# A change to a kernel

A Trainium2 kernel in Tile. Each change is traced through the code before it is run; then its result is given, and at the end why.

## The inputs

From the reference program:

~~~python
D_MODEL = 1024
BATCH = 1
SEQ = 1024
DEPTH = 2
GRID_W = 64
CTX_LEN = 256
EPS = 1e-6
D_FF = 4 * D_MODEL
N_MOD = 6
NA_HEADS = 8
NA_HEAD_DIM = D_MODEL // 16
NA_WIDTH = NA_HEADS * NA_HEAD_DIM
NA_KH = 8
NA_KW = 16
LRU_WIDTH = D_MODEL // 2
LRU_HEADS = 8
LRU_BLOCK = LRU_WIDTH // LRU_HEADS
LRU_CONV = 4
LRU_C = 8.0
GLA_HEADS = 4
GLA_DK = D_MODEL // 16
GLA_DV = D_MODEL // 8
GLA_KEY = GLA_HEADS * GLA_DK
GLA_VAL = GLA_HEADS * GLA_DV
GLA_RANK = 16
GLA_TAU = 16.0
GLA_CHUNK = 64
GQA_HEADS = 8
GQA_KV_HEADS = 2
GQA_HEAD_DIM = D_MODEL // 16
GQA_Q = GQA_HEADS * GQA_HEAD_DIM
GQA_KV = GQA_KV_HEADS * GQA_HEAD_DIM
Q_BLOCK = 128
ROPE_THETA = 10000.0
EVEN_IN = 3 * NA_WIDTH + 2 * LRU_WIDTH
EVEN_SPLITS = (NA_WIDTH, 2 * NA_WIDTH, 3 * NA_WIDTH, 3 * NA_WIDTH + LRU_WIDTH)
ODD_IN = 2 * GLA_KEY + 2 * GLA_VAL + 2 * GLA_RANK + GQA_Q + 2 * GQA_KV
kernel_name = 'hybrid_natten_rglru_gla_gqa_prefix'
F32 = jnp.float32
~~~

The reference program's inputs, by name, type and shape:

~~~text
x: float32 [1, 1024, 1024]
c: float32 [1, 1024]
ctx: float32 [1, 256, 1024]
c_ctx: float32 [1024]
norm1_w: float32 [2, 1024]
norm2_w: float32 [2, 1024]
w_mod: float32 [2, 1024, 6144]
b_mod: float32 [2, 6144]
w_ff1: float32 [2, 1024, 4096]
w_ff2: float32 [2, 4096, 1024]
w_in_even: float32 [1, 1024, 2560]
na_rpb: float32 [1, 8, 15, 31]
lru_conv_w: float32 [1, 4, 512]
lru_conv_b: float32 [1, 512]
lru_wa: float32 [1, 2, 8, 64, 64]
lru_ba: float32 [1, 2, 512]
lru_wx: float32 [1, 2, 8, 64, 64]
lru_bx: float32 [1, 2, 512]
lru_lambda: float32 [1, 2, 512]
w_out_even: float32 [1, 1024, 1024]
w_in_odd: float32 [1, 1024, 2336]
gla_wa2: float32 [1, 2, 16, 256]
gla_ba: float32 [1, 2, 256]
gla_norm_w: float32 [1, 128]
gqa_q_norm_w: float32 [1, 64]
gqa_k_norm_w: float32 [1, 64]
w_out_odd: float32 [1, 1024, 1024]
final_norm_w: float32 [1024]
~~~

## The kernel

This version passes the check below. Parts that the changes do not touch are left out, as marked.

~~~python
from contextlib import ExitStack
from itertools import chain
import numpy as np
import concourse.bass as bass
import concourse.tile as tile
from concourse import mybir
from concourse._compat import with_exitstack
F32 = mybir.dt.float32
F32R = mybir.dt.float32r
I32 = mybir.dt.int32
AF = mybir.ActivationFunctionType
OP = mybir.AluOpType
PSUM = bass.MemoryType.PSUM
DRAM = bass.MemoryType.DRAM
D = 1024
NL = 1024
NC = 256
KT = 8
EPS = 1e-6
NEG = -1e30
CH = [(0, 512), (512, 512), (1024, 256)]
R_N1, R_N2, R_FN, R_CW, R_CB, R_BA, R_BX, R_LAM, R_GB, R_GN, R_QN, R_KN, R_END = (
    0, 16, 32, 40, 56, 60, 68, 76, 84, 88, 89, 90, 91)
class Emit:
    def __init__(self, ctx, tc, A, out, dbg):
# ... lines 26 to 28 left out
        self.cp = e(tc.tile_pool(name="const", bufs=1))
        self.sp = e(tc.tile_pool(name="slots", bufs=45))
        self.fp = e(tc.tile_pool(name="stage", bufs=2))
        self.tp = e(tc.tile_pool(name="temps", bufs=6))
        self.yp = e(tc.tile_pool(name="tiny", bufs=8))
        self.pp = e(tc.tile_pool(name="psum", bufs=8, space=PSUM))
        self.dp = e(tc.tile_pool(name="scratch", bufs=1, space=DRAM))
# ... lines 36 to 40 left out
    def mark(self, s):
        if 'mark' in self.dbg:
            self.dbg['mark'](s)
    def nm(self, s):
        self.n += 1
        return f"{s}{self.n}"
    def S(self, shape, dt=F32, name="s"):
        return self.sp.tile(shape, dt, name=self.nm(name), tag="s", padded_shape=None)
    def T(self, shape, dt=F32, name="t"):
        return self.tp.tile(shape, dt, name=self.nm(name), tag="t")
    def Y(self, shape, name="y"):
        return self.yp.tile(shape, F32, name=self.nm(name), tag="y")
    def C(self, shape, dt=F32, name="c"):
        return self.cp.tile(shape, dt, name=self.nm(name))
    def P(self, shape=(128, 512)):
        return self.pp.tile(list(shape), F32, name=self.nm("ps"), tag="ps")
    def w_plan(self, items):
        self.wplan += items
    def w_dma(self, i):
        key, ap, shape = self.wplan[i]
        st = self.fp.tile([128] + list(shape), F32, name=self.nm("wst"), tag="ws")
        self.nc.sync.dma_start(st, ap)
        self.wstate[i] = (st, shape)
    def w_split(self, i):
        st, shape = self.wstate[i]
        hi = self.S([128] + list(shape), F32R, name="whi")
        lo = self.S([128] + list(shape), F32R, name="wlo")
        self.nc.scalar.copy(hi, st)
        self.nc.gpsimd.tensor_tensor(lo, st, hi.bitcast(F32), op=OP.subtract)
        self.wstate[i] = (hi, lo)
    def w_ahead(self, n_split, n_dma):
        end = len(self.wplan)
        while self.wsp < min(end, self.wpos + n_split):
            self.w_load(self.wsp + 1)
            self.w_split(self.wsp)
            self.wsp += 1
        self.w_load(min(self.wsp + n_dma, self.wpos + n_split + n_dma))
    def w_load(self, upto):
        while self.wd < min(len(self.wplan), upto):
            self.w_dma(self.wd)
            self.wd += 1
    def w_take(self, key, n_split=1, n_dma=2):
        assert self.wplan[self.wpos][0] == key, (key, self.wplan[self.wpos][0])
        i = self.wpos
        self.w_ahead(1, 0)
        self.wpos += 1
        self.w_ahead(n_split, n_dma)
        return self.wstate.pop(i)
    def mm3(self, ps, w, u, start, stop):
        t = self.nc.tensor
        t.matmul(ps, w[0], u[0], start=start, stop=False)
        t.matmul(ps, w[0], u[1], start=False, stop=False)
        t.matmul(ps, w[1], u[0], start=False, stop=stop)
    def split(self, hi, lo, src, scale=None):
        if scale is None:
            self.nc.scalar.copy(hi, src)
            self.nc.vector.tensor_tensor(lo, src, hi.bitcast(F32), op=OP.subtract)
        else:
            self.nc.scalar.activation(hi, src, AF.Copy, scale=scale)
            self.nc.vector.scalar_tensor_tensor(lo, src, scale, hi.bitcast(F32),
                                                op0=OP.mult, op1=OP.subtract)
class Act:
    def __init__(self, E, nk, ctx=True):
        self.E, self.t, self.nk = E, {}, nk
    def tile(self, k, c):
        key = (k, c) if c < 2 else (k // 2, 2)
        if key not in self.t:
            shape = [128, 2, 512] if c < 2 else [128, 2, 2, 256]
            self.t[key] = self.E.S(shape, F32R, name="act")
        return self.t[key]
    def part(self, k, c, i):
        t = self.tile(k, c)
        return t[:, i, :] if c < 2 else t[:, k % 2, i, :]
    def both(self, k, c, lo=0, n=None):
        n = n or CH[c][1]
        return self.part(k, c, 0)[:, lo:lo + n], self.part(k, c, 1)[:, lo:lo + n]
class Res:
    def __init__(self, E, nk, ctx=True):
        self.lat = [E.S([128, 1024], name="hl") for _ in range(nk)]
        self.ctx = [E.S([128, 4, 256], name="hc") for _ in range((nk + 3) // 4)] if ctx else None
    def part(self, k, c):
        return self.lat[k][:, c * 512:c * 512 + 512] if c < 2 else self.ctx[k // 4][:, k % 4, :]
def setup(E):
    nc, A = E.nc, E.A
    E.ident = E.C([128, 128], name="ident")
# ... lines 126 to 129 left out
    E.cs = E.C([128, 8, 32], name="cs")
    nc.gpsimd.memset(E.cs, 0.0)
    E.eps = E.C([128, 1], name="eps")
# ... lines 133 to 135 left out
    E.ones = E.C([128, 128], F32R, name="ones")
# ... lines 137 to 141 left out
    E.mod = [E.C([128, 6, 8, 2], name=f"mod{l}") for l in range(2)]
    E.gain = {}
# ... lines 144 to 146 left out
    def put(r, n, ap):
        nc.sync.dma_start(rows[r:r + n, :], ap)
# ... lines 149 to 163 left out
    E.par = E.C([128, R_END], name="par")
    E.bm = E.C([128, 96], name="bm")
    return rows, brow
def params_turn(E, rows, brow):
    nc = E.nc
    ps = E.P()
    nc.tensor.transpose(ps[:, :R_END], rows, E.ident[:R_END, :R_END])
    nc.tensor.transpose(ps[:, 128:224], brow, E.ident[:96, :96])
    nc.vector.tensor_copy(E.par, ps[:, :R_END])
    nc.vector.tensor_copy(E.bm, ps[:, 128:224])
class Mods:
    def __init__(self, E, passes, ahead):
        self.E, self.plan, self.ahead = E, [p + (k,) for p in passes for k in range(KT)], ahead
        self.got, self.n = [], 0
    def load(self, n):
        wm = self.E.A["w_mod"]
        while self.n < min(n, len(self.plan)):
            kind, l, j, k = self.plan[self.n]
            w = self.E.S([128, 1024], name="wm")
# ... lines 183 to 189 left out
            self.n += 1
    def run(self):
        E, nc = self.E, self.E.nc
        for i, (kind, l, j, k) in enumerate(self.plan):
            self.load(i + 1 + self.ahead)
            w, self.got[i] = self.got[i], None
            if k == 0:
                ps = E.P()
            for g in range(4):
                nc.tensor.matmul(ps[32 * g:32 * g + 32, :256], E.cs[:, k, :], w[:, 256 * g:256 * g + 256],
                                 start=k == 0, stop=k == KT - 1)
            del w
            yield
            if k < KT - 1:
                continue
            t = E.T([128, 256])
            nc.scalar.copy(t, ps[:, :256])
            if kind == "b":
                yield
            pt = ps[:, 256:512]
            for f in range(2):
                nc.tensor.transpose(pt[:, f * 128:f * 128 + 128], t[:, f * 128:f * 128 + 128], E.ident)
            if kind == "b":
                yield
            m, bm = E.mod[l], E.bm[:, l * 48:l * 48 + 48].rearrange("p (j c) -> p j c", j=6)
            for f in range(2):
                src = pt[:, f * 128:f * 128 + 128].rearrange("p (g w) -> p g w", w=32)[:, :, 0:2]
                if kind == "b":
                    dst = m[:, j].rearrange("p (g f) v -> p g f v", f=2)[:, :, f]
                    b = bm[:, j].rearrange("p (g f) -> p g f", f=2)[:, :, f:f + 1]
                    nc.vector.tensor_tensor(dst, src, b.to_broadcast([128, 4, 2]), op=OP.add)
                else:
                    for i in range(2):
                        dst = m[:, i, 4 * j:4 * j + 4].rearrange("p (g f) v -> p g f v", f=2)[:, :, f]
                        b = bm[:, i, 4 * j:4 * j + 4].rearrange("p (g f) -> p g f", f=2)[:, :, f:f + 1]
                        nc.vector.tensor_tensor(dst, src[:, 2 * i:2 * i + 2], b.to_broadcast([128, 2, 2]), op=OP.add)
            if kind == "h":
                make_gain(E, l, 0, 4 * j, 4 * j + 4)
            elif j in (1, 4):
                make_gain(E, l, j // 4, 0, 8)
            yield
def make_gain(E, l, which, a, b):
    r, j = ((R_N1, 1), (R_N2, 4))[which]
    if (l, which) not in E.gain:
        E.gain[l, which] = E.C([128, 8, 2], name="gain")
    g = E.gain[l, which]
    for v in range(2):
        E.nc.vector.scalar_tensor_tensor(g[:, a:b, v], E.mod[l][:, j, a:b, v], 1.0,
                                         E.par[:, r + 8 * l + a:r + 8 * l + b], op0=OP.add, op1=OP.mult)
def mod_part(E, src, r, u, k, c, gain, shift, pool=False):
# ... lines 240 to 254 left out
def start(E):
    nc = E.nc
    E.h_d = E.dp.tile([8, 128, 1280], F32, name="h_d")
# ... lines 258 to 261 left out
    rows, brow = params(E)
    m = Mods(E, [("h", 0, 0), ("h", 0, 1)], 0)
    m.load(8)
    mixer0_plan(E)
    E.w_load(2)
    mods = m.run()
    raw = Res(E, 8)
    ss = E.C([128, 10], name="ss")
# ... lines 270 to 293 left out
    params_turn(E, rows, brow)
    m.load(16)
    u = Act(E, 8)
    for half in range(2):
        for _ in range(9):
            next(mods)
        if half == 0:
            E.w_ahead(2, 0)
        drain(pipe([mod_part(E, raw.part(k, c), rb[0][:, c * 512:c * 512 + 512] if c < 2 else rb[1], u, k, c,
                             E.gain[0, 0], E.mod[0][:, 0], False)
                    for c in range(3) for k in range(4 * half, 4 * half + 4)], 1))
# ... lines 305 to 309 left out
def proj_fm(E, w, u, cs, done):
    for c in cs:
        n = CH[c][1]
        ps = E.P()
        for k in range(KT):
            E.mm3(ps[:, :n], (w[0][:, k, :], w[1][:, k, :]), u.both(k, c), k == 0, k == KT - 1)
            if k % 2 and k < KT - 1:
                yield
        g = done(c, n, ps)
        if g is not None:
            E.bg.append(g)
        yield
def col_units(key, ap, c0, n):
    return [((key, i), ap[:, c0 + i * 128:c0 + i * 128 + 128].rearrange("(k p) o -> p k o", p=128), [8, 128])
            for i in range(n)]
def run(g):
    while True:
        try:
            next(g)
        except StopIteration as e:
            return e.value
def tick(E):
    now, E.bg = E.bg, []
    now = [g for g in now if next(g, "end") != "end"]
    E.bg = now + E.bg
def store(E, dst, src, lag=4):
    def g():
        for _ in range(lag):
            yield
        E.nc.sync.dma_start(dst, src)
    E.bg.append(g())
def flush(E):
    while E.bg:
        tick(E)
def pipe(gens, gap):
    live, n, todo = [], 0, list(gens)
    while live or todo:
        if todo and n % gap == 0:
            live.append(todo.pop(0))
        live = [g for g in live if next(g, "end") != "end"]
        n += 1
        yield
def drain(g):
    for _ in g:
        pass
# ... lines 355 to 372 left out
    E.n8 = E.C([128, 8], name="n8")
    E.p4 = E.C([128, 8], name="p4")
    nc.vector.tensor_scalar(E.n8, s, -8.0, None, op0=OP.mult)
    nc.vector.tensor_scalar(E.p4, s, 4.0, None, op0=OP.mult)
    E.gw = []
# ... lines 378 to 388 left out
def lru_tile(E, j, xl, gl, ct, o_d):
# ... lines 390 to 405 left out
    R, I, A, CD = ([E.S(sh, name="lru") for _ in range(2)] for sh in ([128, 1024],) * 3 + ([128, 4, 256],))
# ... lines 407 to 457 left out
def na_bias_setup(E):
    nc = E.nc
    d = E.dp.tile([128, 135], F32, name="rpb_d")
# ... lines 461 to 466 left out
    E.rpb_d = d
    E.m1 = E.C([128, 64], name="m1")
    nc.sync.dma_start(E.m1, E.A["k_na_mask"])
    E.m2 = E.S([128, 640], name="m2")
# ... lines 471 to 501 left out
def na_head_mask(E, hd, i):
    nc, raw, b2 = E.nc, hd["b1"], hd["b2"]
    if i < 2:
        m2 = E.m2.rearrange("p (e c) -> p e c", c=64)[:, 5 * i:5 * i + 5]
        nc.gpsimd.tensor_tensor(b2[:, 5 * i:5 * i + 5], raw[:, 3 + 5 * i:8 + 5 * i], m2, op=OP.add)
    else:
        r = raw[:, 8 * i - 16:8 * i - 8]
        nc.gpsimd.tensor_tensor(r, r, E.m1[:, None, :].to_broadcast([128, 8, 64]), op=OP.add)
NA_T0 = [0, 0, 0, 1, 2, 3, 4, 4]
NA_NT = [4, 4, 5, 5, 5, 5, 4, 4]
NA_E0 = [7, 5, 0, 0, 0, 0, 3, 1]
class AttnUnit:
    def __init__(self, E, qs, pieces, vtiles, soft, groups, o_ps, fin=None):
        self.E, self.qs, self.pieces, self.vtiles, self.soft = E, qs, pieces, vtiles, soft
        self.groups, self.o_ps, self.fin = groups, o_ps, fin
        self.nt = len(vtiles)
        self.nb = (self.nt + 3) // 4
    def scores(self):
        E, nc = self.E, self.E.nc
# ... lines 521 to 533 left out
    def exp(self):
        for i, s in enumerate(self.ss):
            self.E.nc.scalar.activation(s, s, AF.Exp, bias=self.nm, accum_out=self.st[:, 5 + i:6 + i])
    def norm(self):
        nc, st = self.E.nc, self.st
        if len(self.ss) > 1:
            nc.vector.tensor_tensor(st[:, 5:6], st[:, 5:6], st[:, 6:7], op=OP.add)
        nc.vector.reciprocal(st[:, 7:8], st[:, 5:6])
        for s, n in zip(self.ss, self.groups):
            nc.gpsimd.tensor_tensor(s, s, st[:, 7:8].to_broadcast([128, n]), op=OP.mult)
        self.cols = [s[:, o:o + 128] for s, n in zip(self.ss, self.groups) for o in range(0, n, 128)]
        self.pts = []
    def turn(self, b):
        E, nc = self.E, self.E.nc
        m = min(4, self.nt - 4 * b)
        ps = E.P()
        for t in range(m):
            nc.tensor.transpose(ps[:, t * 128:t * 128 + 128], self.cols[4 * b + t], E.ident)
        pt = E.S([128, m, 2, 128], F32R, name="pt")
        src = ps[:, :m * 128].rearrange("p (t q) -> p t q", q=128)
        nc.scalar.copy(pt[:, :, 0], src)
        nc.vector.tensor_tensor(pt[:, :, 1], src, pt.bitcast(F32)[:, :, 0], op=OP.subtract)
        self.pts.append(pt)
    def values(self):
        o_ps = self.o_ps()
        for t in range(self.nt):
            self.E.nc.tensor.matmul(o_ps, self.vtiles[t], self.pts[t // 4][:, t % 4].rearrange("p a q -> p (a q)"),
                                    start=t == 0, stop=t == self.nt - 1, skip_group_check=True)
def run_attention(E, units, fill=None, lag=3):
    live = [None] * (lag + 3)
    later = []
    units = iter(units)
    while True:
        live = [next(units, None)] + live[:-1]
        if not any(live) and not later:
            return
# ... lines 570 to 572 left out
        if a:
            a.norm()
        if u:
            u.nm = u.nm()
# ... lines 577 to 587 left out
        tick(E)
        if fill is not None:
            next(fill, None)
def attn_out(E, ps, parity, dst, flip=False):
    nc = E.nc
# ... lines 593 to 606 left out
    def __init__(self, E):
        self.E, self.ps = E, None
    def part(self, i):
        def f():
            if self.ps is None:
                self.ps = self.E.P()
            return self.ps[:, i * 256:i * 256 + 256]
        return f
# ... lines 615 to 623 left out
    def soft(pss, ss, st):
        (pa, pb), (s,) = pss, ss
        nc.vector.tensor_tensor_reduce(out=s[:, :na], in0=pa[:, :na], in1=bias[:, :na], scale=1.0, scalar=NEG,
                                       op0=OP.add, op1=OP.max, accum_out=st[:, 0:1])
        nc.vector.tensor_scalar(s[:, na + 256:], pb[:, 256:512], 1.0, None, op0=OP.mult, op1=OP.max,
                                accum_out=st[:, 2:3])
        nc.vector.tensor_tensor_reduce(out=s[:, na:na + 256], in0=pb[:, :256], in1=bias[:, na:], scale=1.0,
                                       scalar=st[:, 0:1], op0=OP.add, op1=OP.max, accum_out=st[:, 1:2])
        def neg():
            nc.vector.tensor_scalar(st[:, 3:4], st[:, 1:2], st[:, 2:3], -1.0, op0=OP.max, op1=OP.mult)
            return st[:, 3:4]
        return neg
    vt = [hd["v"][:, t] for t in range(t0, t0 + nt)] + [hd["x"][:, 3, i * 128:i * 128 + 128] for i in range(2)]
    return AttnUnit(E, q, keys, vt, soft, [na + 512], o_ps, fin)
def na_ctx_unit(E, m, hd, o_ps, fin):
    nc = E.nc
    q = tuple(hd["x"][:, i, m * 128:m * 128 + 128] for i in range(2))
    def soft(pss, ss, st):
        nc.vector.tensor_scalar(ss[0], pss[0][:, :256], 1.0, None, op0=OP.mult, op1=OP.max, accum_out=st[:, 2:3])
        def neg():
            nc.vector.tensor_scalar(st[:, 3:4], st[:, 2:3], -1.0, None, op0=OP.mult)
            return st[:, 3:4]
        return neg
    vt = [hd["x"][:, 3, i * 128:i * 128 + 128] for i in range(2)]
    return AttnUnit(E, q, [[hd["x"][:, 2]]], vt, soft, [256], o_ps, fin)
def na_attention(E, qk_d, v_d, O, head, fill=None):
    heads = {0: head}
    for i in range(4):
        na_head_mask(E, heads[0], i)
    ol = {}
    def head_units(h):
# ... lines 655 to 658 left out
        def fin(pair, m):
            def f():
                rows = slice(par * 64, par * 64 + 64)
                if m < 8:
                    attn_out(E, pair.ps, par, ol[j][0][rows, (m - 1) * 128:(m + 1) * 128], True)
                else:
                    attn_out(E, pair.ps, par, ol[j][1][rows, :])
                return lambda: rest(m)
            return f
        def rest(m):
            if par == 1 and m in (3, 7, 9):
                c = (3, 7, 9).index(m)
                src = ol[j][0][:, c * 512:c * 512 + 512] if c < 2 else ol[j][1]
                E.split(O.part(j, c, 0), O.part(j, c, 1), src)
        for m in range(8):
            if m == 2 and h + 1 < 8:
                heads[h + 1] = na_head_load(E, h + 1, qk_d, v_d)
            if m >= 4 and h + 1 < 8:
                na_head_mask(E, heads[h + 1], m - 4)
            if m % 2 == 0:
                pair = Pair(E)
            yield na_unit(E, h, m, hd, pair.part(m % 2), fin(pair, m) if m % 2 else None)
        pair = Pair(E)
        for m in range(2):
            yield na_ctx_unit(E, m, hd, pair.part(m), fin(pair, 9) if m else None)
    run_attention(E, (g for h in range(8) for g in head_units(h)), fill)
def mixer0_plan(E):
    wi = E.A["w_in_even"][0]
    for nm, c0, j in M0_ORDER:
        if nm == "v":
            for i in range(2):
                E.w_plan([((nm, j, i), wi[i * 512:(i + 1) * 512, c0:c0 + 256].rearrange("(k p) o -> p k o", p=128),
                           [4, 256])])
        else:
            E.w_plan([((nm, j), wi[:, c0:c0 + 128].rearrange("(k p) o -> p k o", p=128), [8, 128])])
    out_plan(E, E.A["w_out_even"][0], 4, 0, (0, 2, 1))
M0_ORDER = ([(nm, c0 + j * 128, j) for j in range(4) for nm, c0 in (("x", 1536), ("g", 2048))]
            + [("v", 1024, 0), ("v", 1280, 1)]
            + [(nm, c0 + j * 128, j) for j in range(4) for nm, c0 in (("q", 0), ("k", 512))])
def mixer0(E, u, st):
    nc = E.nc
    o_d = [E.dp.tile([4, 128, 2, n], F32, name=E.nm("o_d")) for _, n in CH]
    qk_d = [[E.dp.tile([2, 128, 1280], F32, name=E.nm("qk_d")) for _ in range(4)] for _ in range(2)]
    v_d = E.dp.tile([2, 10, 128, 512], F32, name="v_d")
    xg = {}
    E.lrus = []
    def step_lru(n=1):
        for _ in range(n):
            while E.lrus and next(E.lrus[0], "end") == "end":
                E.lrus.pop(0)
    def sink(nm, j):
        if nm == "x":
            xg[j] = [E.S([128, 1024], name="xl"), None, E.S([128, 4, 256], name="ct")]
        elif nm == "g":
            xg[j][1] = E.S([128, 1024], name="gl")
        def done(c, n, ps):
            if nm in "xg":
                i = "xg".index(nm)
                dst = xg[j][i][:, c * 512:c * 512 + 512] if c < 2 else xg[j][2][:, i]
                if nm == "x":
                    nc.scalar.copy(dst, ps[:, :n])
                else:
                    nc.scalar.activation(dst, ps[:, :n], AF.Gelu_apprx_tanh)
            else:
                t = E.S([128, 2, n], F32R, name="qks")
                hi, lo, src = t[:, 0], t[:, 1], ps[:, :n]
                if nm == "q" and c < 2:
                    hi, lo = (a.rearrange("p (r q) -> p r q", q=64)[:, :, ::-1] for a in (hi, lo))
                    src = src.rearrange("p (r q) -> p r q", q=64)
                E.split(hi, lo, src, 0.125 if nm == "q" else None)
                store(E, qk_d["qk".index(nm)][j][:, :, CH[c][0]:CH[c][0] + n].rearrange("i p t -> p i t"),
                      t.bitcast(F32))
        return done
    first = [E.w_take(M0_ORDER[i][::2], 1 - i, 2) for i in range(2)]
    acc = {}
    for half in range(2):
        for c in range(3):
            n = CH[c][1]
            for k in range(4 * half, 4 * half + 4):
                for i in range(2):
                    if k == 0:
                        acc[i, c] = E.P()
                    E.mm3(acc[i, c][:, :n], (first[i][0][:, k], first[i][1][:, k]), u.both(k, c), k == 0, k == KT - 1)
        next(st, None)
    for i, (nm, _, j) in enumerate(M0_ORDER[:2]):
        done = sink(nm, j)
        for c in range(3):
            done(c, CH[c][1], acc.pop((i, c)))
    del first
    next(st, None)
    lru_setup(E)
    na_bias_setup(E)
    E.lrus.append(lru_tile(E, 0, *xg.pop(0), o_d))
    def values(half):
        wv = [E.w_take(("v", half, i)) for i in range(2)]
        for t in range(10):
            c, o = (t // 4, (t % 4) * 128) if t < 8 else (2, (t - 8) * 128)
            ps = E.P()
            for k in range(KT):
                E.mm3(ps[:, :256], u.both(k, c, o, 128), (wv[k // 4][0][:, k % 4], wv[k // 4][1][:, k % 4]),
                      k == 0, k == KT - 1)
                if k == 3:
                    yield
            st = E.T([128, 4, 2, 64], F32R, name="vs")
            E.split(st[:, :, 0], st[:, :, 1], ps[:, :256].rearrange("p (h v) -> p h v", v=64))
            store(E, v_d[half, t], st.bitcast(F32).rearrange("p h i v -> p (h i v)"))
            yield
    for nm, c0, j in M0_ORDER[2:]:
        for i, _ in enumerate(values(j) if nm == "v" else proj_fm(E, E.w_take((nm, j), 2, 2), u, range(3), sink(nm, j))):
            tick(E)
            step_lru(i % 2)
        if nm == "g":
            E.lrus.append(lru_tile(E, j, *xg.pop(j), o_d))
        if (nm, j) == ("q", 3):
            head = na_head_load(E, 0, qk_d, v_d)
    while E.lrus:
        step_lru()
        tick(E)
    E.mark('na')
    O = Act(E, 4)
    def load(t, c):
        for k in range(4) if c < 2 else (0, 2):
            nc.sync.dma_start(t.tile(k, c).bitcast(F32),
                              o_d[c][k] if c < 2 else o_d[c][k:k + 2].rearrange("k p i t -> p k i t"))
    res = []
    def rest():
        mods = Mods(E, [("b", 0, j) for j in (2, 3, 4, 5)] + [("b", 1, 0), ("b", 1, 1)], 3).run()
        for _ in range(11):
            next(mods)
            yield
        for _ in out_early(E, 0, (0, 2, 1), load):
            next(mods, None)
            yield
        flush(E)
        res.append(load_res(E))
        while next(mods, "end") != "end":
            yield
    fill = rest()
    na_attention(E, qk_d, v_d, O, head, fill)
    drain(fill)
    return O, res[0]
def load_res(E, ctx=True):
    h = Res(E, 8, ctx)
    nc = E.nc
    for k in range(8):
        nc.sync.dma_start(h.lat[k], E.h_d[k, :, 0:1024])
    if ctx:
        for i in range(2):
            nc.sync.dma_start(h.ctx[i], E.h_d[i * 4:i * 4 + 4, :, 1024:1280].rearrange("k p t -> p k t"))
    return h
def twice(g):
    while next(g, "end") != "end":
        next(g, None)
        yield
def step(g, n=1):
    for _ in range(n):
        if g is not None:
            next(g, None)
def out_plan(E, w, early, late, cs):
    for k0, keys in ((early, [("we", c) for c in cs]), (late, ["wo"])):
        rows = w[k0 * 128:(k0 + 4) * 128].rearrange("(k p) o -> p k o", p=128)
        for key in keys:
            E.w_plan([((key, i), rows[:, :, i * 256:i * 256 + 256], [4, 256]) for i in range(4)])
def out_early(E, l, cs, load):
    nc = E.nc
    gate = E.mod[l][:, 2]
    def put(ps, both, n, c, m, v):
        nc.scalar.activation(both[:, 1], ps[:, :m], AF.Copy, scale=gate[:, n, v:v + 1])
        yield
        nc.gpsimd.tensor_tensor(both[:, 0], both[:, 0], both[:, 1], op=OP.add)
        yield
        yield
        nc.sync.dma_start(E.h_d[n, :, CH[c][0]:CH[c][0] + m], both[:, 0])
    for c in cs:
        m = CH[c][1]
        v = 0 if c < 2 else 1
        O = Act(E, 4)
        load(O, c)
        for n in range(8):
            if n % 2 == 0:
                w = E.w_take((("we", c), n // 2), 1, 1)
            both = E.S([128, 2, m], name="he")
            nc.sync.dma_start(both[:, 0], E.h_d[n, :, CH[c][0]:CH[c][0] + m])
            yield
            ps = E.P()
            o = n % 2 * 128
            for k in range(4):
                E.mm3(ps[:, :m], (w[0][:, k, o:o + 128], w[1][:, k, o:o + 128]), O.both(k, c), k == 0, k == 3)
            E.bg.append(put(ps, both, n, c, m, v))
            yield
def out_proj(E, l, O, h, c, W, fill=None):
    nc = E.nc
    gate = E.mod[l][:, 2]
    v = 0 if c < 2 else 1
    m = CH[c][1]
    for n in range(8):
        if n // 2 not in W:
            W[n // 2] = E.w_take(("wo", n // 2), 1, 2)
        w, o = W[n // 2], n % 2 * 128
        ps = E.P()
        for k in range(4):
            E.mm3(ps[:, :m], (w[0][:, k, o:o + 128], w[1][:, k, o:o + 128]), O.both(k, c), k == 0, k == 3)
            if k == 1:
                step(fill, 2)
        nc.vector.scalar_tensor_tensor(h.part(n, c), ps[:, :m], gate[:, n, v:v + 1], h.part(n, c),
                                       op0=OP.mult, op1=OP.add)
        step(fill, 2)
def rms_bcast(E, tiles, n, ones, inv, lag=3):
    nc = E.nc
    acc = None
    for t in tiles:
        q = E.T([128, n])
        nc.scalar.activation(q, t, AF.Square)
        if acc is None:
            acc = q
        else:
            nc.vector.tensor_tensor(acc, acc, q, op=OP.add)
        yield
    sq = E.S([128, 2, n], F32R, name="sq")
    E.split(sq[:, 0], sq[:, 1], acc)
    for _ in range(lag):
        yield
    ps = E.P()
    for i in range(2):
        nc.tensor.matmul(ps[:, :n], ones, sq[:, i], start=i == 0, stop=i == 1)
    yield
    r = E.T([128, n])
    nc.scalar.activation(r, ps[:, :n], AF.Sqrt, bias=E.eps, scale=inv)
    nc.vector.reciprocal(r, r)
    yield
    return r
def norm_mod(E, h, u, c, gain, shift):
    n = CH[c][1]
    r = yield from rms_bcast(E, [h.part(k, c) for k in range(KT)], n, E.ones, 1.0 / D, 6)
    yield from pipe([mod_part(E, h.part(k, c), r, u, k, c, gain, shift) for k in range(KT)], 1)
def ff_ops(cs, G=2, lead=False):
    ops = []
    n = 32 // G
    for g in range(n):
        for c in cs:
            ops.append((1, g, c))
            prev = (g, cs[cs.index(c) - 1]) if c != cs[0] else (g - 1, cs[-1])
            if prev[0] >= 0:
                ops.append((2,) + prev)
    ops.append((2, n - 1, cs[-1]))
    if lead:
        a, b = cs
        ops = [(1, 0, a), (1, 1, a), (2, 0, a), (1, 0, b), (2, 1, a), (1, 1, b), (2, 0, b),
               (1, 2, a), (2, 1, b)] + [o for o in ops if o[1] > 1 and o != (1, 2, a)]
    if len(cs) == 3:
        a, b, c = cs
        g, h = n - 2, n - 1
        ops = [o for o in ops if o[1] < g and o != (2, g - 1, c)] + [
            (1, g, a), (2, g - 1, c), (1, g, b), (2, g, a), (1, h, a), (2, g, b), (1, h, b), (2, h, a),
            (1, g, c), (1, h, c), (2, h, b), (2, g, c), (2, h, c)]
    return ops
def ff_plan(E, l, ops, G=2):
    w1, w2 = E.A["w_ff1"][l], E.A["w_ff2"][l]
    seen = set()
    for kind, g, _ in ops:
        if (kind, g) in seen:
            continue
        seen.add((kind, g))
        for i in range(g * G, g * G + G):
            if kind == 1:
                ap, shape = w1[:, i * 128:(i + 1) * 128].rearrange("(k p) o -> p k o", p=128), [8, 128]
            else:
                ap, shape = w2[i * 128:(i + 1) * 128, :], [1024]
            E.w_plan([((f"w{kind}", l, i), ap, shape)])
def ff(E, l, u, h, ops, G=2, fill=None, after=None):
    nc = E.nc
    gate = E.mod[l][:, 5]
    hid, W = {}, {}
    fills = [fill] if fill is not None else []
    left = {}
    for o in ops:
        left[o[2]] = left.get(o[2], 0) + (o[0] == 2)
    pace = 3
    def tick(n):
        for _ in range(n):
            while fills and next(fills[0], "end") == "end":
                fills.pop(0)
    def ff1(g, c):
        n = CH[c][1]
        for i in range(G):
            w = W[1, g][i]
            ps = E.P()
            for k in range(KT):
                E.mm3(ps[:, :n], (w[0][:, k], w[1][:, k]), u.both(k, c), k == 0, k == KT - 1)
            r = E.T([128, n])
            nc.scalar.activation(r, ps[:, :n], AF.Relu)
            nc.gpsimd.tensor_tensor(r, r, r, op=OP.mult)
            t = (E.S if c < 2 else E.T)([128, 2, n], F32R, name="hid")
            E.split(t[:, 0], t[:, 1], r)
            hid[g, c, i] = t
            tick(2 * pace + 1 if c < 2 else pace)
    def ff2(g, c):
        n = CH[c][1]
        v = 0 if c < 2 else 1
        for o in range(8):
            ps = E.P()
            for i in range(G):
                w, t = W[2, g][i], hid[g, c, i]
                E.mm3(ps[:, :n], (w[0][:, o * 128:o * 128 + 128], w[1][:, o * 128:o * 128 + 128]),
                      (t[:, 0], t[:, 1]), i == 0, i == G - 1)
            nc.vector.scalar_tensor_tensor(h.part(o, c), ps[:, :n], gate[:, o, v:v + 1], h.part(o, c),
                                           op0=OP.mult, op1=OP.add)
            if o % 2:
                tick(pace + 1 if c < 2 else 1)
        for i in range(G):
            del hid[g, c, i]
    last = {o[:2]: i for i, o in enumerate(ops)}
    def need(i):
        if i < len(ops) and ops[i][:2] not in W:
            kind, g, _ = ops[i]
            E.w_ahead(G, 0)
            W[kind, g] = [E.w_take((f"w{kind}", l, g * G + j), 0, 0) for j in range(G)]
            E.w_load(E.wpos + 2)
    need(0)
    for i, (kind, g, c) in enumerate(ops):
        need(i + 1)
        if i + 4 > len(ops):
            E.w_ahead(i + 4 - len(ops), 2)
        (ff1, ff2)[kind - 1](g, c)
        if last[kind, g] == i:
            del W[kind, g]
        left[c] -= kind == 2
        if kind == 2 and left[c] == 0 and after is not None:
            fills.append(after(c))
            pace = 1
    return fills
O_GQ, O_GK, O_GV, O_GG, O_LR, O_Q, O_K, O_V = 0, 256, 512, 1024, 1536, 1568, 2080, 2208
def gqa_setup(E):
    nc = E.nc
    b = E.T([128, 128])
    nc.vector.memset(b, 0.0)
    for h in range(2):
        nc.vector.memset(b[h * 64:h * 64 + 64, h * 64:h * 64 + 64], 1.0)
    E.blk = E.C([128, 128], F32R, name="blk")
    nc.vector.tensor_copy(E.blk, b)
def head_norm(E, ps, n, w, c, cosin, put):
    nc = E.nc
    f = E.S([128, n], name="hf")
    nc.scalar.copy(f, ps[:, :n])
    r = yield from rms_bcast(E, [f], n, E.blk, 1.0 / 64, 6)
    nc.vector.scalar_tensor_tensor(f, f, w, r, op0=OP.mult, op1=OP.mult)
    if cosin is not None:
        cos, sin = (t[:, c * 512:c * 512 + 512] for t in cosin)
        g = E.S([128, n], name="hg")
        nc.vector.stream_shuffle(g, f, [(i + 16) % 32 for i in range(32)])
        nc.gpsimd.tensor_tensor(f, f, cos, op=OP.mult)
        nc.gpsimd.tensor_tensor(g, g, sin, op=OP.mult)
        yield
        yield
        nc.vector.tensor_tensor(f, f, g, op=OP.add)
    put(f)
    yield
def gqa_unit(E, q, kl, kc, vl, vc, m, o_ps, fin):
    nc = E.nc
    qs = tuple(t[:, m * 128:m * 128 + 128] for t in q)
    pieces = [[kl[:, 0:512]], [kl[:, 512:1024]], [kc]]
    def soft(pss, ss, st):
        for i in range(3):
            n = 512 if i < 2 else 256
            dst = ss[0][:, i * 512:i * 512 + 512] if i < 2 else ss[1]
            nc.vector.tensor_scalar(dst, pss[i][:, :n], 1.0, None, op0=OP.mult, op1=OP.max,
                                    accum_out=st[:, i:i + 1])
        nc.vector.tensor_tensor(st[:, 3:4], st[:, 0:1], st[:, 1:2], op=OP.max)
        def neg():
            nc.vector.tensor_scalar(st[:, 4:5], st[:, 3:4], st[:, 2:3], -1.0, op0=OP.max, op1=OP.mult)
            return st[:, 4:5]
        return neg
    vt = [vl[:, t] for t in range(8)] + [vc[:, t] for t in range(2)]
    return AttnUnit(E, qs, pieces, vt, soft, [1024, 256], o_ps, fin)
def gqa_load(E, q_d, h):
    j, o = h // 2, (h % 2) * 64
    q = []
    for i in range(2):
        t = E.S([128, 1024], F32R, name="qst")
        for z in range(2):
            E.nc.sync.dma_start(t.bitcast(F32)[z * 64:z * 64 + 64], q_d[j][i, o:o + 64, :])
        q.append(t)
    return q
def gqa_attention(E, q_d, q0, kl, kc, vl, vc, O, fill=None):
    heads = {0: q0}
    ol = {}
    def units():
        for h in range(8):
            j, par, g = h // 2, h % 2, h // 4
            if par == 0:
                ol[j] = E.S([128, 1024], name="ol")
            q = heads.pop(h)
            for m in range(8):
                if m == 2 and h + 1 < 8:
                    heads[h + 1] = gqa_load(E, q_d, h + 1)
                if m % 2 == 0:
                    pair = Pair(E)
                yield gqa_unit(E, q, kl[g], kc[g], vl[g], vc[g], m, pair.part(m % 2),
                               fin(pair, m, j, par) if m % 2 else None)
    def fin(pair, m, j, par):
        def f():
            attn_out(E, pair.ps, par, ol[j][par * 64:par * 64 + 64, (m - 1) * 128:(m + 1) * 128])
            return lambda: rest(m, j, par)
        return f
    def rest(m, j, par):
        if par == 1 and m % 4 == 3:
            c = m // 4
            E.split(O.part(j, c, 0), O.part(j, c, 1), ol[j][:, c * 512:c * 512 + 512])
    run_attention(E, units(), fill)
def gla_dir(E, d, j, R):
    nc = E.nc
    b = E.par[:, R_GB + d * 2 + j:R_GB + d * 2 + j + 1]
    gl, el = E.S([128, 1024], name="gl"), E.S([128, 1024], name="el")
    if d == 0:
        R["cx"] = E.S([128, 4, 256], name="cx")
    gc, ec = R["cx"][:, 2 * d], R["cx"][:, 2 * d + 1]
    part = lambda t, tc, c: t[:, c * 512:c * 512 + 512] if c < 2 else tc
# ... lines 1076 to 1121 left out
    for _ in range(3):
# ... lines 1123 to 1157 left out
    order = ([8, 9] + list(range(8))) if d == 0 else ([9, 8] + list(range(7, -1, -1)))
    yield from pipe([batch(order[:2]), batch(order[2:6]), batch(order[6:])], 2)
    nc.gpsimd.tensor_tensor(ss, ss, dec[:, 0, 0:8, None].to_broadcast([128, 8, 128]), op=OP.mult)
    R["ss", d] = ss
    yield
def gla_out(E, c, head, R):
# ... lines 1164 to 1193 left out
    nc.scalar.copy(f, po)
    r = yield from rms_bcast(E, [f], 512, E.ones, 1.0 / 128, 5)
    nc.vector.scalar_tensor_tensor(f, f, E.par[:, R_GN:R_GN + 1], r, op0=OP.mult, op1=OP.mult)
    nc.gpsimd.tensor_tensor(f, f, sg, op=OP.mult)
# ... lines 1198 to 1208 left out
    def unit(key, c0, n=128):
        E.w_plan([(key, wi[:, c0:c0 + n].rearrange("(k p) o -> p k o", p=128), [8, n])])
    def values(j):
        for i in range(2):
            c0 = O_GV + j * 256
            E.w_plan([(("gv", j, i), wi[i * 512:i * 512 + 512, c0:c0 + 256].rearrange("(k p) o -> p k o", p=128),
                       [4, 256])])
# ... lines 1216 to 1222 left out
def mixer1(E, u, norms):
# ... lines 1224 to 1228 left out
    q_d = [E.dp.tile([2, 128, 1024], F32, name=E.nm("q_d")) for _ in range(4)]
    k_d = E.dp.tile([2, 128, 1280], F32, name="k_d")
    sg_d = E.dp.tile([4, 128, 1024], F32, name="sg_d")
    o_d = E.dp.tile([2, 4, 128, 2, 512], F32, name="go_d")
    wq, wk = E.par[:, R_QN:R_QN + 1], E.par[:, R_KN:R_KN + 1]
    def spill(dst, c, n, scale=None):
        def put(f):
            t = E.S([128, 2, n], F32R, name="qkst")
            E.split(t[:, 0], t[:, 1], f, scale)
            store(E, dst[:, :, CH[c][0]:CH[c][0] + n].rearrange("i p t -> p i t"), t.bitcast(F32))
        return put
    def k_done(c, n, ps):
        return head_norm(E, ps, n, wk, c, cosin if c < 2 else None, spill(k_d, c, n))
    v_d = E.dp.tile([2, 128, 10, 128], F32, name="gv_d")
# ... lines 1243 to 1257 left out
    def q_done(j):
        return lambda c, n, ps: head_norm(E, ps, n, wq, c, cosin, spill(q_d[j], c, n, 0.125))
    def drive(main, side=None, per=1):
        for _ in main:
            tick(E)
            step(side, per)
    def g_done(j):
        def f(c, n, ps):
            t = E.T([128, n])
            nc.scalar.activation(t, ps[:, :n], AF.Silu)
            store(E, sg_d[j, :, c * 512:c * 512 + 512], t)
        return f
    def ev(dst, cdst=None):
        def f(c, n, ps):
            nc.scalar.copy(dst[:, c * 512:c * 512 + 512] if c < 2 else cdst, ps[:, :n])
        return f
    def norm_steps():
        while norms:
            if next(norms[0], "end") == "end":
                norms.pop(0)
            yield
    R = {"sg_d": sg_d, "o_d": o_d, "kg": {}, "qg": {}, "kgc": {}, "v": {}}
    mx = E.S([128, 4, 256], name="glac")
    vt = []
    wlr = E.S([128, 8, 32], name="wlr")
    nc.sync.dma_start(wlr, E.A["w_in_odd"][0, :, O_LR:O_LR + 32].rearrange("(k p) o -> p k o", p=128))
    wt = E.S([128, 1024], name="glaw")
    R["lr"], R["lrc"] = E.S([128, 1024], name="lr"), mx[:, 0]
    R["wa2"] = wt[:, 0:512].rearrange("p (d o) -> p d o", d=2)
    R["tri"] = wt[:, 512:768].rearrange("p (d t) -> p d t", d=2)
    R["ones"] = wt[:, 768:896]
    nc.gpsimd.memset(wt[:, 0:512], 0.0)
    nc.gpsimd.memset(R["ones"], 1.0)
    for d in range(2):
        for g in range(4):
            nc.sync.dma_start(R["wa2"][32 * g + d * 16:32 * g + d * 16 + 16, d], E.A["gla_wa2"][0, d])
    nc.sync.dma_start(R["tri"], E.A["k_tri"])
    R["qg"][0] = E.S([128, 1024], name="qg")
    dones = [v_done, g_done(0), g_done(1), ev(R["qg"][0])]
    ws = [E.w_take(key, M1_FIRST - 1 - i, 0) for i, key in enumerate(M1_ORDER[:M1_FIRST])]
    E.w_load(E.wpos + 2)
    side = norm_steps()
    for c in (0, 2, 1):
        for i in range(M1_FIRST):
            if i == 0 or c < 2:
                drive(proj_fm(E, ws[i], u, [c], dones[i]), side, 2)
        while len(norms) > (0, 0, 1)[c]:
            step(side)
    del ws
    def low_rank():
        for c in range(3):
            n = CH[c][1]
            ps = E.P()
            for k in range(KT):
                g = k % 4
                for i in range(2):
                    nc.tensor.matmul(ps[32 * g:32 * g + 32, :n], wlr[:, k], u.part(k, c, i).bitcast(F32),
                                     start=k < 4 and i == 0, stop=k >= 4 and i == 1)
            nc.scalar.copy(R["lr"][:, c * 512:c * 512 + 512] if c < 2 else R["lrc"], ps[:, :n])
            yield
    def values(j):
        if j == 0:
            vt.extend(E.S([128, 2, 512], name="vtok") for _ in range(5))
            R["v"].update({t: vt[t // 2][:, t % 2] for t in range(10)})
        wv = [E.w_take(("gv", j, i)) for i in range(2)]
        for t in (8, 9, 0, 1, 2, 3, 4, 5, 6, 7):
            c, o = (t // 4, (t % 4) * 128) if t < 8 else (2, (t - 8) * 128)
            ps = E.P()
            for k in range(KT):
                E.mm3(ps[:, :256], u.both(k, c, o, 128), (wv[k // 4][0][:, k % 4], wv[k // 4][1][:, k % 4]),
                      k == 0, k == KT - 1)
                if k == 3:
                    yield
            nc.scalar.copy(R["v"][t][:, j * 256:j * 256 + 256], ps[:, :256])
            yield
    cut = M1_ORDER.index(("gv", 1))
    def unit(nm, j):
        if nm == "gv":
            return values(j)
        if nm == "lr":
            return low_rank()
        w = E.w_take((nm, j), 2 if (nm, j) in M1_ORDER[:cut] else 1)
        if nm == "gk":
            R["kg"][j], R["kgc"][j] = E.S([128, 1024], name="kg"), mx[:, 1 + j]
            return proj_fm(E, w, u, (2, 0, 1), ev(R["kg"][j], R["kgc"][j]))
        if nm == "gq":
            R["qg"][j] = E.S([128, 1024], name="qg")
            return proj_fm(E, w, u, range(2), ev(R["qg"][j]))
        if nm == "k":
            return proj_fm(E, w, u, range(3), k_done)
        return proj_fm(E, w, u, range(2), (q_done if nm == "q" else g_done)(j))
    for nm, j in M1_ORDER[M1_FIRST:cut]:
        drive(unit(nm, j))
    E.mark('gla')
    ready = set()
    def gla():
        for j in range(2):
            while j and not ready:
                yield
            yield from pipe([gla_dir(E, d, j, R) for d in range(2)], 2)
            if j == 0:
                R["att"] = E.S([128, 2, 4, 128], name="att")
                nc.gpsimd.memset(R["att"], 0.0)
            yield from pipe([gla_out(E, c, 2 * j + h, R) for h in range(2) for c in range(2)], 3)
    side = gla()
    for nm, j in M1_ORDER[cut:]:
        drive(unit(nm, j), side, 1 + (nm == "gg"))
        if nm == "gq":
            ready.add(1)
    E.mark('gqa')
    O = Act(E, 4)
    kl, vl = [], []
    kc = E.S([128, 4, 256], F32R, name="kc")
    for g in range(2):
        kl.append(E.S([128, 1024], F32R, name="kl"))
        vl.append(E.S([128, 8, 128], F32R, name="vl"))
        nc.sync.dma_start(vl[g].bitcast(F32), v_d[g, :, 0:8])
        nc.sync.dma_start(kc.bitcast(F32)[:, 2 + g], v_d[g, :, 8:10].rearrange("p t v -> p (t v)"))
        for i in range(2):
            nc.sync.dma_start(kl[g].bitcast(F32)[i * 64:i * 64 + 64], k_d[i, g * 64:g * 64 + 64, 0:1024])
            nc.sync.dma_start(kc.bitcast(F32)[i * 64:i * 64 + 64, g], k_d[i, g * 64:g * 64 + 64, 1024:1280])
    q0 = gqa_load(E, q_d, 0)
    for _ in range(8):
        step(side)
        tick(E)
    res = []
    def load(t, c):
        for k in range(4):
            nc.sync.dma_start(t.tile(k, c).bitcast(F32), o_d[c, k])
    def rest():
        mods = Mods(E, [("b", 1, j) for j in (2, 3, 4, 5)], 2).run()
        yield from twice(side)
        for _ in range(11):
            next(mods)
            yield
        for _ in out_early(E, 1, (0, 1), load):
            next(mods, None)
            yield
        flush(E)
        res.append(load_res(E, False))
        while next(mods, "end") != "end":
            yield
    fill = rest()
    gqa_attention(E, q_d, q0, kl, [kc[:, g] for g in range(2)], vl,
                  [kc[:, 2 + g].rearrange("p (t v) -> p t v", t=2) for g in range(2)], O, fill)
    drain(fill)
    return O, res[0]
def final(E, h, c, fw):
    nc = E.nc
    for i in range(4):
        t0 = c * 512 + i * 128
        st = E.Y([128, 8], name="fst")
        pss = []
        for b in range(2):
            ps = E.P()
            for k in range(4):
                nc.tensor.transpose(ps[:, k * 128:k * 128 + 128],
                                    h.lat[b * 4 + k][:, t0:t0 + 128], E.ident)
            q = E.T([128, 512])
            nc.scalar.activation(q, ps, AF.Square, accum_out=st[:, b:b + 1])
            pss.append(ps)
            yield
        nc.vector.tensor_tensor(st[:, 2:3], st[:, 0:1], st[:, 1:2], op=OP.add)
        nc.scalar.activation(st[:, 3:4], st[:, 2:3], AF.Sqrt, bias=E.eps, scale=1.0 / D)
        nc.vector.reciprocal(st[:, 4:5], st[:, 3:4])
        o = E.S([128, 1024], name="o")
        for b in range(2):
            nc.vector.scalar_tensor_tensor(o[:, b * 512:b * 512 + 512], pss[b], st[:, 4:5],
                                           fw[:, b * 512:b * 512 + 512], op0=OP.mult, op1=OP.mult)
        nc.sync.dma_start(E.out[0, t0:t0 + 128], o)
        yield
@with_exitstack
def kernel_body(ctx: ExitStack, tc: tile.TileContext, A, out, dbg=None, upto=99):
    E = Emit(ctx, tc, A, out, dbg)
    nc = E.nc
    def dump(h, ctxp=True):
        for k in range(8):
            nc.sync.dma_start(dbg["dbg"][k, :, 0:1024], h.lat[k])
        if ctxp:
            for i in range(2):
                nc.sync.dma_start(dbg["dbg"][i * 4:i * 4 + 4, :, 1024:1280].rearrange("k p t -> p k t"), h.ctx[i])
    E.mark('setup')
    setup(E)
    st = start(E)
    u = next(st)
    E.mark('mixer0')
    O, h0 = mixer0(E, u, st)
    del u
    if upto == 1:
        for k in range(8):
            for c in range(3):
                t = E.T([128, CH[c][1]])
                nc.vector.tensor_tensor(t, O.part(k, c, 0).bitcast(F32), O.part(k, c, 1).bitcast(F32), op=OP.add)
                nc.sync.dma_start(dbg["dbg"][k, :, CH[c][0]:CH[c][0] + CH[c][1]], t)
        return
    E.mark('out0')
    ops0 = ff_ops([0, 2, 1])
    ff_plan(E, 0, ops0)
    mixer1_plan(E)
    u = Act(E, 8)
    norm = [norm_mod(E, h0, u, c, E.gain[0, 1], E.mod[0][:, 3]) for c in range(3)]
    W = {}
    out_proj(E, 0, O, h0, 0, W)
    out_proj(E, 0, O, h0, 2, W, norm[0])
    out_proj(E, 0, O, h0, 1, W, chain(norm[0], norm[2]))
    drain(chain(norm[0], norm[2]))
    del O, W
    if upto == 2:
        return dump(h0)
    E.mark('ff0')
    u1 = Act(E, 8)
    def norm1(c):
        yield from norm_mod(E, h0, u1, c, E.gain[1, 0], E.mod[1][:, 0])
        for k in range(8 if c < 2 else 0):
            nc.sync.dma_start(E.h_d[k, :, c * 512:c * 512 + 512], h0.part(k, c))
    fills = ff(E, 0, u, h0, ops0, fill=norm[1], after=norm1)
    del u
    if upto == 3:
        return dump(h0)
    E.mark('mixer1')
    O, h = mixer1(E, u1, fills)
    if upto == 5:
        for k in range(8):
            for c in range(2):
                t = E.T([128, CH[c][1]])
                nc.vector.tensor_tensor(t, O.part(k, c, 0).bitcast(F32), O.part(k, c, 1).bitcast(F32), op=OP.add)
                nc.sync.dma_start(dbg["dbg"][k, :, CH[c][0]:CH[c][0] + CH[c][1]], t)
        return
    E.mark('out1')
    ops1 = ff_ops([0, 1], lead=True)
    ff_plan(E, 1, ops1)
    u = Act(E, 8)
    norm = [norm_mod(E, h, u, c, E.gain[1, 1], E.mod[1][:, 3]) for c in range(2)]
    W = {}
    out_proj(E, 1, O, h, 0, W)
    out_proj(E, 1, O, h, 1, W, norm[0])
    drain(norm[0])
    del O, W
    if upto == 6:
        return dump(h, False)
    E.mark('ff1')
    fw = E.S([128, 1024], name="fw")
    nc.sync.dma_start(fw, E.A["final_norm_w"].rearrange("(o f) -> o f", o=1).to_broadcast([128, 1024]))
    fills = ff(E, 1, u, h, ops1, fill=norm[1], after=lambda c: final(E, h, c, fw))
    E.mark('final')
    for f in fills:
        drain(f)
def na_masks():
    qc = np.arange(64)
    st = np.clip(qc - 8, 0, 48)
    c = np.arange(64)
    ok = (c[None] >= st[:, None]) & (c[None] < st[:, None] + 16)
    m = np.where(ok, 0.0, NEG).astype(np.float32)
    m1 = np.concatenate([m[::-1], m[::-1]], 0)
    m2 = np.repeat(m1[:, None, :], 10, 1)
    m2[:64, 8:] = NEG
    m2[64:, 0] = NEG
    m2[64:, 9] = NEG
    return np.ascontiguousarray(m1), np.ascontiguousarray(m2.reshape(128, 640))
def constants():
    m1, m2 = na_masks()
    p = np.arange(128)
    pos = np.where((p % 64 < 32)[:, None], (np.arange(1024) // 64)[None], (np.arange(1024) % 64)[None]).astype(np.float32)
    inv = np.float32(10000.0) ** (-(np.arange(16, dtype=np.float32)) / np.float32(16))
    ang = (pos * inv[p % 16][:, None]).astype(np.float32)
    sin = np.sin(ang) * np.where(p % 32 < 16, -1.0, 1.0).astype(np.float32)[:, None]
    rope = np.stack([np.cos(ang), sin], 1).astype(np.float32)
    tri = np.stack([p[:, None] <= p[None], p[:, None] >= p[None]], 1).astype(np.float32)
    return {"k_rope": rope, "k_tri": tri, "k_ident": np.eye(128, dtype=np.float32), "k_na_mask": m1, "k_na_mask2": m2}
_INS = ["x", "c", "ctx", "c_ctx", "norm1_w", "norm2_w", "w_mod", "b_mod", "w_ff1", "w_ff2", "w_in_even", "na_rpb",
        "lru_conv_w", "lru_conv_b", "lru_wa", "lru_ba", "lru_wx", "lru_bx", "lru_lambda", "w_out_even", "w_in_odd",
        "gla_wa2", "gla_ba", "gla_norm_w", "gqa_q_norm_w", "gqa_k_norm_w", "w_out_odd", "final_norm_w"]
def kernel(**inputs):
    import concourse.bacc as bacc
    from concourse.bass_utils import run_bass_kernel_spmd
    nc = bacc.Bacc("TRN2", target_bir_lowering=False, num_devices=1)
    arrays, A = {}, {}
    for name, a in [(n, inputs[n]) for n in _INS] + list(constants().items()):
        a = np.ascontiguousarray(a)
        arrays[f"in_{name}"] = a
        A[name] = nc.dram_tensor(f"in_{name}", a.shape, mybir.dt.from_np(a.dtype), kind="ExternalInput").ap()
    out = nc.dram_tensor("out_0", (1, NL, D), F32, kind="ExternalOutput").ap()
    with tile.TileContext(nc) as tc:
        kernel_body(tc, A, out)
    r = run_bass_kernel_spmd(nc, [arrays], core_ids=[0])
    return r.results[0]["out_0"]
~~~

## The check

Each version is built for the chip and then run in the instruction-level simulator with its race detector on. The run must end, and the outputs must be finite and agree with the reference within bounds. A version can fail by a data race, a semaphore race, a deadlock, NaN or inf, wrong values, a read of memory that it has not written, or a refusal by the build. The simulator fills memory that was never written with NaN and refuses most reads of bytes that still belong to an earlier tile. Tile gives a tile its slot at its first write; tiles of one tag take their slots in the order in which the code first writes them, while other ready work may be reordered; a deadlock over slots is found when the kernel is built. The race detector takes semaphore waits and drains, with what follows from them, as order. Queue order serves between TensorE's matmuls and transposes, except in the row-tile case below; on another engine it does not order a compute instruction's write after an earlier compute instruction's read, whatever the distance. It also counts as data races, when nothing orders them, two engines on one PSUM bank and 32-partition quadrant, reads included; two matmuls from different row tiles of one tiling mode into one bank and quadrant; and two Pool instructions in which different Q7 cores both read or both write the same 16 partitions, the cores being counted from each operand's start partition. A wait on an engine's compute instruction covers its earlier compute instructions. Most reads of SBUF or PSUM bytes last written under another tensor's name are refused, padding included.

## Change 1, to the kernel above

~~~diff
--- before.py
+++ after.py
@@ -782,7 +782,7 @@
                               o_d[c][k] if c < 2 else o_d[c][k:k + 2].rearrange("k p i t -> p k i t"))
     res = []
     def rest():
-        mods = Mods(E, [("b", 0, j) for j in (2, 3, 4, 5)] + [("b", 1, 0), ("b", 1, 1)], 3).run()
+        mods = Mods(E, [("b", 0, j) for j in (2, 3, 4)], 2).run()
         for _ in range(11):
             next(mods)
             yield
@@ -925,7 +925,7 @@
             else:
                 ap, shape = w2[i * 128:(i + 1) * 128, :], [1024]
             E.w_plan([((f"w{kind}", l, i), ap, shape)])
-def ff(E, l, u, h, ops, G=2, fill=None, after=None):
+def ff(E, l, u, h, ops, G=2, fill=None, after=None, slow=None):
     nc = E.nc
     gate = E.mod[l][:, 5]
     hid, W = {}, {}
@@ -952,6 +952,8 @@
             E.split(t[:, 0], t[:, 1], r)
             hid[g, c, i] = t
             tick(2 * pace + 1 if c < 2 else pace)
+            if c < 2:
+                step(slow)
     def ff2(g, c):
         n = CH[c][1]
         v = 0 if c < 2 else 1
@@ -1385,18 +1387,12 @@
         for k in range(4):
             nc.sync.dma_start(t.tile(k, c).bitcast(F32), o_d[c, k])
     def rest():
-        mods = Mods(E, [("b", 1, j) for j in (2, 3, 4, 5)], 2).run()
         yield from twice(side)
-        for _ in range(11):
-            next(mods)
+        for _ in range(5):
             yield
-        for _ in out_early(E, 1, (0, 1), load):
-            next(mods, None)
-            yield
+        yield from out_early(E, 1, (0, 1), load)
         flush(E)
         res.append(load_res(E, False))
-        while next(mods, "end") != "end":
-            yield
     fill = rest()
     gqa_attention(E, q_d, q0, kl, [kc[:, g] for g in range(2)], vl,
                   [kc[:, 2 + g].rearrange("p (t v) -> p t v", t=2) for g in range(2)], O, fill)
@@ -1470,7 +1466,11 @@
         yield from norm_mod(E, h0, u1, c, E.gain[1, 0], E.mod[1][:, 0])
         for k in range(8 if c < 2 else 0):
             nc.sync.dma_start(E.h_d[k, :, c * 512:c * 512 + 512], h0.part(k, c))
-    fills = ff(E, 0, u, h0, ops0, fill=norm[1], after=norm1)
+    mods = Mods(E, [("b", 0, 5)] + [("b", 1, j) for j in range(6)], 1).run()
+    for _ in range(11):
+        next(mods)
+    fills = ff(E, 0, u, h0, ops0, fill=norm[1], after=norm1, slow=mods)
+    drain(mods)
     del u
     if upto == 3:
         return dump(h0)
~~~

### Trace

1. The diff, hunk by hunk.
 - mixer0 `rest`: modulation list cut from six items to (0,2), (0,3), (0,4); ahead 3 to 2. Touches "s" slots (`wm`), one "ps" bank, one "t" tile, `E.mod`, `E.gain`.
 - `ff` gains `slow=None`.
 - `ff1`: one `step(slow)` after each tile when c < 2.
 - mixer1 `rest`: `Mods` removed; 11 yields become 5; `out_early` runs without interleaving; the last mods loop goes.
 - `kernel_body`: new `Mods` with (0,5) and (1,0)..(1,5), ahead 1, advanced 11 times, passed as `slow`, drained after `ff`.

2. Does each modulation part exist before it is read? For kind "b", each of eight `k` trips yields once. The trip with k = 7 then resumes: copy and yield (9th), transposes and yield (10th), adds, gain and yield (11th). One item is 11 calls.
 - In mixer0, 11 calls finish (0,2) before `gate = E.mod[l][:, 2]` is used. `out_early` has 3·8·2 = 48 yields, enough for the other 22 calls, which make `mod[0][:,3]` and `gain[0,1]`; `drain(fill)` also runs first.
 - The 11 calls in `kernel_body` finish (0,5), the gate that `ff2` reads.
 - (1,0) and (1,1) need 22 slow steps. `norm1` is a generator, so `E.gain[1, 0]` is looked up only when it is first advanced.

3. When is that? `ff_ops([0, 2, 1])` gives 16 groups and ends (1,14,0),(2,13,1),(1,14,2),(2,14,0),(1,15,0),(2,14,2),(1,15,2),(2,15,0),(1,14,1),(1,15,1),(2,15,2),(2,14,1),(2,15,1). `left[0]` reaches 0 at (2,15,0). By then ff1 has run 16 groups for c = 0 and 14 for c = 1, two tiles each: 60 steps, against 22 needed. All 64 steps are taken by (1,15,1); `drain(mods)` takes the last two of 66. `mod[1][:,2..5]` and `gain[1,1]` therefore exist before mixer1. No key is missing and no read comes early.

4. Slots: can 45 "s" slots of 4 KiB deadlock in ff0? `h0` is 8 + 2 = 10 slots, `u` is 16 + 4 = 20, each W pair group is 4. A tile frees at its last accessor: at (1,15,2) the code takes W[2,15], and counting dead c = 0 tiles of `u` would give 10 + 20 + 16 + 2 = 48, beyond the pool that the unchanged code fits in. `wm` with ahead 1 holds one tile between steps and two during a matmul step.
 - Middle trip, (1,g+1,0): 30 + W[2,g] 4 + W[1,g+1] 4 + hid 4 = 42, plus 2 = 44.
 - (2,14,0): `need(i + 1)` takes W[1,15] while W[1,14] and W[2,14] live: 30 + 12 + hid[14,0] 2 = 44. By then 58 steps are done, at k = 2 of the last item, so one `wm` is held: 45.
 - (1,15,0), first tile: 30 + 12 + 1 hid = 43, one held `wm` makes 44; `step(slow)` is step 59, k = 3, and loads one more: 45.
 - (1,15,0), second tile: its hid tile is first written after the last matmul that reads `u` at c = 0, so eight slots are free by then.
 The sum meets the 45 exactly and does not exceed it. No other S tile on the printed lines spans this stretch: `norm[1]` has ended, and `O` and the mixer0 tiles have had their last access.

5. Late in ff0: at (1,14,1), 10 + 16 W + 8 `u` + 2 hid + 2 `wm` = 38, and `norm1(0)` has had only a few ticks. The last `wm` dies at step 63, before mixer1 weights are prefetched in the last three ops. That leaves room.

6. Temps, tag "t", six slots. The mods tile `t` lives from the 9th to the 10th call of an item. For (1,0) these are slow steps 9 and 10, in (1,2,0); `norm[1]` has finished by (1,0,1), which reads its output. Ordinary trips hold two hid tiles for c = 2, one `r` and one `t`: 4. At the end `t` is written at step 64 and read in the drain. Through (2,15,2) there are hid[15,2] 2, `t` 1 and at tick 16 the norm's `r`: 4. In (2,14,1) hid is gone, leaving `t`, `r` and the `mod_part` temps. `mod_part` is not printed; yet `norm[1]` runs it with `r` and two hid tiles live in the unchanged (2,0,0), one tile more than here.

7. PSUM: a mods `ps` stays open over 11 slow steps, while `ff` and the norm take their own tiles from the eight banks. The Trainium skill says that `first_mm` clears the whole 2 KiB bank over the quadrants written. The four groups g write different quadrants, and the transposes into `ps[:, 256:512]` follow the finished, copied sums, so no open sum loses its bits. All matmuls use K = 128, hence no second row tile.

8. Mixer1 with fewer yields: can `out_early` read `o_d` before the store is emitted? `store` appends a generator with four yields, so its DMA comes on the fifth tick. `run_attention` calls `tick(E)` and then `next(fill, None)`. If the last gla step appends at fill trip N and `twice` ends at M ≥ N, the five yields fall at M to M+4, and `load` runs at M+5, after that trip's tick. The tick at N+5 ≤ M+5 has issued the DMA. This closes by one trip for the default lag; the lines of `gla_out` that store are left out, so its lag is not visible.

9. `load_res` comes six trips earlier in attention. It takes eight slots, while the three `wm` slots of the removed Mods are gone; attention holds its tiles periodically by head and `O` only grows, so earlier is not a fuller moment on the printed lines. `h_d` for layer 1 is written by `norm1` before mixer1 ends its norms, and `flush` still precedes the reload.

10. Operands are of existing kinds, and Tile orders the Vector writes of `E.mod` against the readers. The riskiest place is the extra `wm` at (1,15,0), held to 45 of 45 by `self.load(i + 1 + self.ahead)` with ahead 1; the second is the five-yield gap. Neither yields a fault on the printed lines. The forecast is that the version passes, with slot deadlock as the main remaining doubt.

Verdict before the run: it passes the check (chance of passing: 77 in 100).

### Result

The version passed the check.

## Why change 1 passed

A near version produced NaN or inf:

~~~text
NonfiniteError: go_d_14531 has 131072 nan elements, 100%
~~~

From that version to this one:

~~~diff
--- before.py
+++ after.py
@@ -1389,4 +1389,6 @@
     def rest():
         yield from twice(side)
+        for _ in range(5):
+            yield
         yield from out_early(E, 1, (0, 1), load)
         flush(E)
~~~

The fragile place is the gap between the last gla store and the first load. `store` only appends a generator; with `lag=4` it yields on four ticks and issues its DMA on the fifth. `load` reads `o_d[c, k]`, the scratch named "go_d". A DRAM read emitted before its write finds no earlier write to wait for.

In mixer1's `rest`, `yield from twice(side)` is followed by `for _ in range(5):`. If the last store is appended at fill trip N and `twice` ends at M, with N ≤ M, the yields cover M to M+4 and `load` runs at M+5. `tick(E)` precedes `next(fill, None)` in `run_attention`, so tick N+5 has issued the DMA. Formerly the eleven `next(mods)` yields supplied this gap.

The near version differs only by these two lines. There `out_early` starts on trip M itself, while stores may still wait in `E.bg`. Its message gives 131072 NaN elements in go_d, 100%: 128·2·512, exactly one `o_d[c, k]` piece, never written. Which head and half it is, the message does not name; head 3 of the c = 0 load is likely. The `gla_out` lines that store are not printed, so its lag is inferred.

On a chip. No chip run of this version is shown, and a pass in the simulator leaves that open.

The trace in hindsight. The forecast was right. Step 8 decided it: it found the store-to-load gap and counted the five yields against the fifth tick. Its own bound, tick N+5 against load M+5 with N ≤ M, would allow the same trip, where `tick(E)` stands before `next(fill, None)`. The printed `pipe` yields once more after its last advance, so `twice` ends no earlier than trip N+1, and "This closes by one trip" holds for the default lag, though the step does not show why. Step 10 ranked this gap second, behind the 45-slot count; the near run shows the gap to be the live risk.

Recounted and holding: 66 remaining mods calls, 64 slow steps, 60 by (2,15,0), 45 slots at (1,15,0). The pass settles the slot-deadlock doubt. Steps 6, 8 and 9 leaned on left-out lines of `mod_part`, `gla_out` and attention.

To carry over. When work interleaved in a generator is moved out, count whether its yields also gave deferred stores the ticks they need before a later load of the same DRAM scratch is emitted.
